# A change to a kernel

A Trainium2 kernel in raw Bass. Each change is traced through the code before it is run; then its result is given, and at the end why.

## The inputs

From the reference program:

~~~python
D_MODEL = 1024
BATCH = 1
SEQ = 256
DEPTH = 2
MEM_LEN = 256
D_RG = 1024
RG_BLOCKS = 4
RG_BLOCK = D_RG // RG_BLOCKS
RG_C = 8.0
CONV_W = 4
D_ML = 1024
ML_HEADS = 4
ML_HEAD_DIM = D_ML // ML_HEADS
ML_CHUNK = 128
D_XA = 1024
XA_HEADS = 4
XA_HEAD_DIM = D_XA // XA_HEADS
N_BRANCH = 3
N_IN = 2 * D_RG + 2 * D_ML + 2 * ML_HEADS + D_XA + N_BRANCH * D_MODEL
D_FF = 3584
N_EXPERTS = 8
TOP_K = 2
MOE_BLOCK = 128
N_DENSE = (DEPTH + 1) // 2
N_MOE = DEPTH // 2
EPS = 1e-6
GRID_W = 64
CTX_LEN = 256
HEAD_DIM = 64
ROPE_BASE = 10000.0
NORM_EPS = 1e-6
NEG_INF = -1e30
Q_BLOCK = 128
DIFF_HEADS = 4
DIFF_WIDTH = DIFF_HEADS * 2 * HEAD_DIM
NA_HEADS = 8
NA_WIDTH = NA_HEADS * HEAD_DIM
NA_MAX_ROWS = 8
NA_COLS = 16
AB_Q_COLS = DIFF_WIDTH + NA_WIDTH
AB_IN = 3 * DIFF_WIDTH + 3 * NA_WIDTH
AB_OUT = DIFF_WIDTH + NA_WIDTH
GQA_HEADS = 16
GQA_KV_HEADS = 4
GQA_GROUP = GQA_HEADS // GQA_KV_HEADS
SWA_WINDOW = 128
C_Q_COLS = GQA_HEADS * HEAD_DIM
C_KV_COLS = GQA_KV_HEADS * HEAD_DIM
def setup_inputs(seed=0):
    out = dict(first_inputs(seed))
    for name, value in second_inputs(seed + 1).items():
        if name != "x":
            out[name + "_2"] = value
    return out
def setup_inputs(seed=0):
    import zlib
    import numpy as np
    out = dict(_drawn_inputs(seed))
    spreads = {}
    factors = {'rg_b_a': 8.0,
     'rg_b_x': 4.862,
     'ml_b_i': 64.0,
     'mem_norm_g': 7.4,
     'norm_g_2': 8.0,
     'diff_lambda_2': 8.0,
     'diff_sub_g_2': 8.0,
     'na_rpb_2': 8.0,
     'attn_sinks_2': 8.0,
     'final_g_2': 32.132}
    for name, (base, spread) in spreads.items():
        noise = np.random.default_rng([zlib.crc32(name.encode()), seed]).standard_normal(out[name].shape)
        drawn = base * np.exp(spread * noise) if base else spread * noise
        out[name] = jnp.asarray(drawn.astype(out[name].dtype))
    for name, factor in factors.items():
        out[name] = (out[name] * factor).astype(out[name].dtype)
    return out
~~~

## The kernel

This version passes the check below. Parts that the changes do not touch are left out, as marked.

~~~python
import itertools
from contextlib import ExitStack
import numpy as np
import concourse.bass as bass
from concourse import mybir
ALU = mybir.AluOpType
ACT = mybir.ActivationFunctionType
F32 = mybir.dt.float32
F32R = mybir.dt.float32r
U32 = mybir.dt.uint32
AX = mybir.AxisListType.X
T = 256
D = 1024
# ... lines 14 to 54 left out
class Engine:
    def __init__(self, ledger, eng, tag, counting):
        self.ledger, self.eng, self.tag, self.counting = ledger, eng, tag, counting
# ... lines 58 to 66 left out
    def wait_ge(self, what, *key):
        what = self.pre + what
        if self.counting:
            return
        n = self.ledger.value[(what,) + key]
        if self.seen.get(what, 0) < n:
            self.eng.wait_ge(self.ledger.sem(what), n)
            self.seen[what] = n
# ... lines 75 to 86 left out
    def wait_for(self, thing):
        n = self.ledger.value[thing]
        if self.seen.get(thing[0], 0) < n:
            self.eng.wait_ge(self.ledger.sem(thing[0]), n)
# ... lines 91 to 124 left out
class Tile:
    def __init__(self, src, kb, nc, split, phase):
        self.src, self.kb, self.nc, self.split, self.phase = src, kb, nc, split, phase
        self.n = self.s = self.key = self.slot = self.turn = self.before = self.after = self.h = self.l = self.raw = self.end = None
class Stage:
    def __init__(self, name, form, evac, w, kb, c0, ncols, src, ready=(), norm=None, n0=0, n=T, **more):
        self.name, self.form, self.evac, self.w, self.kb, self.c0, self.ncols = name, form, evac, w, kb, c0, ncols
        self.src, self.ready, self.norm, self.n0, self.n, self.more = src, ready, norm, n0, n, more
    def items(self, t):
        if self.form == "rows":
            return [2 * t, 2 * t + 1]
        if self.form == "tok":
            tbs = self.more["tbs"]
            return [t * len(tbs) + j for j in range(len(tbs))]
        return list(range(8))
class Rotation:
    def __init__(self):
        self.at, self.had, self.place, self.before, self.held = {}, {}, {}, {}, set()
    def take(self, key, choices, hold=False):
        for _ in choices:
            i = choices[self.at.get(choices, 0) % len(choices)]
            self.at[choices] = self.at.get(choices, 0) + 1
            if i not in self.held:
                break
        else:
            raise RuntimeError("all are held")
        self.place[key], self.before[key] = i, self.had.get(i)
        self.had[i] = key
        if hold:
            self.held.add(i)
    def let(self, key):
        self.held.discard(self.place[key])
FG, BG, ALL = (0, 1, 2, 3), (4, 5, 6, 7), (4, 5, 6, 7, 0, 1, 2, 3)
MOEB = (0, 1, 2, 3, 4, 7)
TMP4 = (0, 1, 2, 3)
class Chain:
    def __init__(self, steps):
        self.steps, self.at = steps, 0.0
COST = {"ada": 1.9, "turned": 0.9, "sub1": 0.43, "rope1": 0.43, "acol": 0.5, "if": 5.8, "router": 6.9, "tt": 0.9}
class Plan:
    def __init__(self, io, mem, v):
        self.io = io
        self.units, self.tiles, self.tile, self.stage = [], [], {}, {}
        self.region, self.phase, self.by_split = [], 0, {}
        self.banks, self.tmp, self.pp, self.pt = Rotation(), Rotation(), Rotation(), Rotation()
        self.heads, self.norms, self.ropes = {}, {}, {}
        self.side, self.live, self.lanes, self.clock = [], [], 2, 0.0
        self.n = {"split": 0, "small": 0}
        self.bgc, self.ppc, self.ptc, self.tmpc, self.tmpg = BG, TMP4, (0, 1), TMP4, TMP4
        self.ready, self.scored = set(), set()
        self.small = {}
        self.ada = [(l, q) for l in range(2) for q in range(12)]
        self.asked, self.unturned, self.copied, self.fill_at, self.late = [], [], None, 0.0, []
        first_order(self)
        second_order(self)
        place_tiles(self.tiles, mem, v)
        place_tiles(self.other[0], mem, v)
        self.units = splits_ahead(self.units, self.tiles, self.tile)
        self.region = splits_ahead(self.region, self.other[0], self.other[1])
    def put(self, *unit, cost=0.0):
        self.units.append(unit)
        self.clock += cost or COST.get(unit[0], 0.0)
    def add_tile(self, key, src, kb, nc, split=True, slot=None, after=()):
        t = Tile(src, kb, nc, split, self.phase)
        t.n, t.key, t.slot, t.after = len(self.tiles), key, slot, after
        if split:
            t.s = self.n["split"]
            self.by_split[t.s] = t
            self.n["split"] += 1
        self.tiles.append(t)
        self.tile[key] = t
        return t
    def weight(self, key, w, i, kb=8, nc=256, split=True, **where):
        return self.add_tile(key, w[i], kb, nc, split, **where)
    def bank(self, key, choices=None, hold=False):
        choices = choices or FG
        if all(i in self.banks.held for i in choices):
            choices = ALL
        self.banks.take(key, choices, hold)
    def swap(self):
        mine = self.tiles, self.tile, self.banks, self.tmp, self.by_split
# ... lines 206 to 212 stand in the diff
    def begin(self, g, t):
        self.stage[g.name] = g
        tile = self.weight((g.name, t), g.w, g.c0 // 256 + t, g.kb)
        for i in g.items(t):
            tile.end = (g.name, i)
    def block(self, g, t, i, after=None, side=None):
        n = T if side is not None else g.n
        parts = (4 if n == 512 else 2) if g.form == "rows" else 1
        if not side:
            self.bank((g.name, i), None, side == 0)
            if g.evac in ("conv_ml", "silu", "gate"):
                self.tmp.take(("tmp", g.name, i), self.tmpg)
        cost = 0.357 * n / 256 * (2 if g.form in ("diag", "dtok") else g.kb) / parts
        for part in range(parts):
            self.put("lin", g.name, t, i, part, parts, side, cost=cost)
            if part == parts - 1 and side != 0:
                self.soon()
                if side == 1:
                    self.banks.let((g.name, i))
                if g.evac in ("conv_rg", "conv_ml"):
                    self.late += [[1, ("cva", g.name, i)], [2, ("cvd", g.name, i)]]
                if g.evac == "branch" and g.more["br"] == 2:
                    self.late += [[1, ("mga", g.more["l"], i)], [2, ("mgd", g.more["l"], i)]]
                if after is not None:
                    after(i)
            self.weave()
    def early(self, tiles):
        for g, t in tiles:
            self.begin(g, t)
            self.put("tile", (g.name, t))
            for i in g.items(t):
                if g.form == "rows":
                    self.block(g, t, i, None, 0)
                elif i % 4 < 2:
                    self.block(g, t, i)
    def rest(self, tiles, after=None):
        for g, t in tiles:
            for i in g.items(t):
                if g.form == "rows":
                    self.block(g, t, i, after, 1)
                elif i % 4 >= 2:
                    self.block(g, t, i)
    def until(self, done, fill=False):
        while not all(x in self.ready for x in done):
            if not self.weave() and not (fill and self.fill()):
                self.clock = max(self.clock, min([c.at for c in self.live] or [0.0])) + 0.01
    def gap(self, us, fill=False):
        end = self.clock + us
        while self.clock < end:
            if not self.weave() and not (fill and self.fill()):
                self.clock += 0.2
    def soon(self, flush=False):
        for x in list(self.late):
            x[0] -= 1
            if x[0] <= 0 or flush:
                self.late.remove(x)
                if isinstance(x[1], tuple):
                    self.put(*x[1])
                else:
                    x[1]()
    def lin_all(self, g, after=None):
        for t in range(g.ncols // 256 if g.form in ("rows", "tok") else 1):
            self.lin(g, t, after)
    def norm(self, name, **spec):
        self.norms[name] = spec
    def squares(self, name, k0, k1):
        self.put("nsq", name, k0, k1)
    def sums(self, name, k0, k1):
        if k0 == 0:
            self.bank(("norm", name), self.bgc, True)
        self.put("nsum", name, k0, k1, cost=0.43 * (k1 - k0))
    def root(self, name):
# ... lines 285 to 297 left out
    def follow(self, name):
        def after(i):
            self.squares(name, i, i + 1)
            if i:
                self.sums(name, i - 1, i)
            if i == 7:
                self.sums(name, 7, 8)
        return after
    def modulation(self, n, slots=None, after=()):
        for _ in range(min(n, len(self.ada))):
            l, q = self.ada.pop(0)
            for j in range(2):
                t = self.weight(("ada", l, q, j), self.io["ada_w"][l], 2 * q + j, split=False,
                                slot=slots.pop(0) if slots else None, after=after)
                t.end = ("ada", l, q)
            self.put("loads", ("ada", l, q, 1))
            self.asked.append((l, q))
    def modulate(self):
        if not self.asked:
            return False
        l, q = self.asked.pop(0)
        self.bank(("ada", l, q), self.bgc, True)
        self.put("ada", l, q)
        self.unturned.append((l, q))
        return True
    def turn_one(self):
# ... lines 324 to 328 left out
        if self.unturned:
            self.copied = self.unturned.pop(0)
            self.put("adac", *self.copied)
            self.banks.let(("ada",) + self.copied)
        return some
    def fill(self):
# ... lines 335 to 338 left out
        if not self.asked:
            self.modulation(1, [0, 1])
        self.fill_at = self.clock + 6.0
        return self.modulate()
    def head(self, name, nk, qbs=2, members=1, bias=False, sub=False, **spec):
        self.heads[name] = dict(nk=nk, qbs=qbs, members=members, bias=bias, sub=sub, **spec)
        u = 0.43 * nk / 256
        def chain():
            if spec["kind"] == "near" and bias:
# ... lines 348 to 350 left out
                t = self.add_tile(("bias", hd), self.io["bias"][hd], 1, 512, split=False, slot=10 + hd % 2,
                                  after=() if hd > 1 else [("ps", "v", f"d0.{i}") for i in range(4)] + [("ps", "v", f"n0.{i}") for i in range(8)])
                t.end = ("s", name, 1, 0)
# ... lines 354 to 422 left out
            if c.at > self.clock:
                continue
            some = True
            wait = next(c.steps, None)
            if wait is None:
                self.live.remove(c)
            else:
                c.at = self.clock + wait
        return some
    def drain(self, lanes=2, fill=False, then=None):
        self.soon(True)
        had, ahead = (self.bgc, self.lanes), 0
        self.bgc, self.lanes = ALL, lanes
        while self.side or self.live:
            if then and not self.side and ahead < NHL:
                ahead += 1
                self.put("tile", then, ahead)
            if not self.weave() and not (fill and self.fill()):
                self.clock = max(self.clock, min(c.at for c in self.live)) + 0.01
        self.bgc, self.lanes = had
RINGS = (NRAW, NRAW + len(RING2), NRAW)
def place_tiles(tiles, mem, v):
    had, turns, n = {}, {}, 0
    for t in tiles:
        m = t.kb * t.nc
        if t.slot is None:
            t.slot = n % RINGS[t.phase]
            n += 1
        t.turn = turns[t.slot] = turns.get(t.slot, 0) + 1
        t.before = had.get(t.slot)
        if t.phase == 1 and t.slot >= NRAW and (t.before is None or t.before.phase == 0):
            t.after = [("p_hi", "mg1", 7), ("lo", "mg1", 3), ("ps", "br2_1", 7)]
        had[t.slot] = t
        t.raw = v.raws[t.slot][:, 0:m].rearrange("p (k n) -> p k n", n=t.nc)
        if t.split:
            t.h, t.l = (mem[x][:, t.s % NHL, 0:m].rearrange("p (k n) -> p k n", n=t.nc) for x in ("WH", "WL"))
def splits_ahead(units, tiles, tile):
    at, need, newest, by_s = {}, {}, -1, []
    for pos, (kind, *args) in enumerate(units):
        if kind == "lin":
            at[args[0], args[2]] = pos
        elif kind in ("ada", "if", "router", "pair"):
            at[(kind, *args)] = pos
        elif kind == "mga" and args[1] == 7:
            at["pair", f"mg{args[0]}"] = pos
        elif kind == "up":
            at["up", args[3], args[0], args[1], args[2]] = pos
        elif kind == "down":
            at["dn", args[2], args[0], args[1]] = pos
        elif kind == "s":
            at["s", args[0], args[1], args[2]] = pos
        elif kind == "kout":
            at[tuple(args)] = pos
    for t in tiles:
        if t.before is not None:
            newest = max(newest, at[t.before.end])
        if t.after:
            newest = max(newest, *(at[x[1:]] if x[0] == "ps" and x[1] != "v" else at["pair", "mg1"] if x[1] == "mg1" else -1 for x in t.after))
        if t.split:
            by_s.append(t)
            need[t.s] = max(newest, at[by_s[t.s - NHL].end] if t.s >= NHL else -1)
    out, made = [], 0
    for pos, u in enumerate(units):
        if u[0] == "tile":
            s = tile[u[1]].s
            ahead = s + (u[2] if len(u) > 2 else NHL)
            while made < min(ahead, len(need)) and (need[made] < pos or made == s):
                made += 1
            u = u[0:2] + (made,)
        out.append(u)
    return out
def first_order(p):
# ... lines 495 to 511 stand in the diff
            return Stage(f"{name}{l}", form, evac, w, 8, c0, ncols, src, l=l, **more)
        x_in, mem_in = dict(norm=f"x{l}"), dict(norm=f"mem{l}")
        rg, ay = L("rg", "rows", "conv_rg", win, 0, D, h, **x_in), L("ay", "rows", "gelu", win, D, D, h, **x_in)
        mu, og = L("mu", "rows", "conv_ml", win, 2 * D, D, h, **x_in), L("og", "rows", "og", win, 3 * D, D, h, **x_in)
        kvK = L("kvK", "rows", "f32", io["w_kv"][l], 0, D, p2, dst="F7", **mem_in)
        kvV = L("kvV", "tok", "vtok", io["w_kv"][l], D, D, p2, tbs=(0, 1), **mem_in)
        q = L("q", "rows", "f32", win, 4 * D, D, h, dst="F2", **x_in)
        if l == 0:
            p.norm("mem0", src="F1", tmp="F2", gain=("mem_norm_g0", 8), dst=p2)
        else:
            p.root("x1")
            p.apply("x1")
            for t in range(3):
                p.lin(kvK, t)
        for t in range(4):
# ... lines 527 to 532 stand in the diff
        p.lin_all(L("rga", "diag", "tanh_r", io["rg_w_a"][l], 0, 256, p1, ready=cv))
        p.lin_all(L("rgx", "diag", "tanh_i", io["rg_w_x"][l], 0, 256, p1, ready=cv))
        p.drain()
        def rg_chain(l=l):
            for k0 in range(0, 8, 2):
                for step, wait in enumerate((7.0, 5.0, 4.0)):
                    p.put("rgc", l, k0, step)
                    yield wait
        p.side.append(Chain(rg_chain()))
        for t in range(3 * l, 4):
            p.lin(kvK, t)
        p.lin_all(kvV)
        p.lin_all(q)
        p.drain()
        p.weight(("if", l), io["w_if"], l, nc=8).end = ("if", l)
        p.bank(("if", l), BG)
        p.put("tile", ("if", l))
        p.put("if", l)
        def rows(l=l):
            for step in range(4):
                p.put("row", l, step)
                yield 6.0
        p.side.append(Chain(rows()))
        for hd in range(4):
            p.head(f"mem{l}.{hd}", 256, kind="mem", hd=hd, l=l)
        p.lanes = 3
        for t in range(4):
            p.lin(og, t)
            p.lin(mu, t)
        p.lanes = 2
        p.drain()
        u = [("cv_lo", f"mu{l}", 7)]
        p.lin_all(L("mq", "diag", "f32", io["ml_w_q"][l], 0, 256, p2, ready=u, dst="F5"))
        p.lin_all(L("mk", "diag", "f32", io["ml_w_k"][l], 0, 256, p2, ready=u, dst="F6"))
        p.put("pair", f"yrg{l}")
        p.lin_all(L("mv", "dtok", "vdtok", io["ml_w_v"][l], 0, 256, p1, ready=u))
        p.put("pair", f"xa{l}")
        started = False
        branches = [(2 * br, gi, wname, pr, pname) for br, (gi, wname, pr, pname) in enumerate(
            ((0, "w_br_rg", p2, "yrg"), (2, "w_br_xa", p1, "xa"), (1, "w_br_ml", p2, "yml")))]
        for br, (_, gi, wname, pr, pname) in enumerate(branches):
            gs = L(f"gate{br}_", "rows", "gate", win, (5 + gi) * D, D, h, gi=gi, **x_in)
            bs = L(f"br{br}_", "rows", "branch", io[wname][l], 0, D, pr, br=br, gate=gs.name,
                   **(dict(norm=f"yml{l}") if br == 2 else dict(ready=[("lo", f"{pname}{l}")])))
            for t in range(4):
                if br == 1 and t == 0:
                    p.side.append(Chain(yml_chain(p, l)))
                p.lin(gs, t)
                if br == 2 and t == 0:
                    p.drain()
                if not started:
                    started = True
                    p.bank(("acol", l), BG)
                    p.put("acol", l)
                    p.ml_done = set()
                    for hd in range(4):
                        p.side.append(Chain(ml_chain(p, l, hd)))
                p.lin(bs, t)
        p.soon(True)
        p.norm(f"f{l}", src="X", tmp="F4", gain=(f"norm_ffn_g{l}", 8), dst=h, of=f"wo{l}")
# ... lines 593 to 599 stand in the diff
                p.put("iota")
        p.root(f"f{l}")
        if l == 0:
            while p.modulate():
                pass
            p.apply("f0")
            p.put("memload", 1)
            p.norm("mem1", src="F1", tmp="F2", gain=("mem_norm_g1", 8), dst=p2)
            p.norm("x1", src="X", tmp="F4", gain=("norm_mix_g1", 8), dst=h, of="ffnc3")
            mem1 = p.normed("mem1")
            def begin():
                p.side.append(Chain(itertools.islice(mem1, 3)))
            def end():
                p.drain()
                p.apply("mem1")
            swiglu_order(p, "ffn", io["ffn_w1"][0], io["ffn_w3"][0], "ffn_w2_0", 3584, h, (p2, p1), dict(norm="f0"), "addx",
                         hooks={3: begin, "end": end}, after=p.follow("x1"))
        else:
            p.apply("f1")
            t = p.weight(("router",), io["router_w"], 0, nc=8, split=False)
            t.end = ("router",)
            p.put("loads", ("router",))
            p.modulation(6)
            p.bank(("router",), BG)
            p.put("router")
            for q_ in (0, 2):
                for tb in range(2):
                    p.bank(("tt", q_, tb))
                    p.put("tt", q_, tb)
            for _ in range(3):
                p.modulate()
            p.bank(("mkT",), BG)
            p.bank(("pos",), BG)
            p.put("slots")
            p.put("ctxload")
            while p.asked:
                p.turn_one()
                p.modulate()
            p.put("tile", ("up", 0, 0, 0, 0))
            while p.turn_one():
                pass
            p.units += experts_order(p, 0)
            p.phase = 2
            p.put("open", 2)
            had = p.tiles, p.tile, p.banks, p.tmp, p.by_split, p.n["split"]
            p.tiles, p.tile, p.banks, p.tmp, p.by_split, p.n["split"] = [], {}, Rotation(), Rotation(), {}, 0
            p.region = experts_order(p, 1)
            p.other = p.tiles, p.tile, p.banks, p.tmp, p.by_split
            p.tiles, p.tile, p.banks, p.tmp, p.by_split, p.n["split"] = had
            p.put("region")
def yml_chain(p, l):
    for hd in range(4):
        while hd not in p.ml_done:
            yield 0.5
        p.put("yml", l, hd)
        yield 1.0
def ml_chain(p, l, hd):
    waits = (3.0, 2.0, 2.0, 1.0, 7.0, 3.0, 5.0)
    for step in range(7):
        if step in (0, 1, 5):
            p.bank(("ml", l, hd, step), p.bgc, step == 1)
        if step == 3:
            p.bank(("ml", l, hd, 3, "n"), p.bgc, True)
            p.bank(("ml", l, hd, 3, "d"), p.bgc, True)
        p.put("ml", l, hd, step, cost=(0.86, 1.72, 0.0, 2.6, 0.0, 0.86, 0.0)[step])
        if step == 2:
            p.banks.let(("ml", l, hd, 1))
        if step == 4:
            p.banks.let(("ml", l, hd, 3, "n"))
            p.banks.let(("ml", l, hd, 3, "d"))
        yield waits[step]
    p.ml_done.add(hd)
def swiglu_order(p, name, w1, w3, w2, f, src, hids, ready, evac, n=T, hooks={}, after=None, **more):
    fb = f // 128
    groups = [(g, min(8, fb - g)) for g in range(0, fb, 8)]
    second = []
    for i, (g, nfb) in enumerate(groups):
        hid = hids[i % len(hids)]
        if i in hooks:
            hooks[i]()
        if second and second[-1].src == hid:
            p.lin_all(second.pop())
        s1 = Stage(f"{name}a{i}", "rows", "silu", w1, 8, g * 128, nfb * 128, src, n=n, **ready)
        s3 = Stage(f"{name}b{i}", "rows", "up", w3, 8, g * 128, nfb * 128, src, n=n, other=s1.name, hid=hid,
                   before=f"{name}c{i - len(hids)}" if i >= len(hids) else None, **ready)
        for t in range(nfb // 2):
            p.lin(s1, t)
            p.lin(s3, t)
            p.turn_one()
        if second:
            p.lin_all(second.pop())
        second.append(Stage(f"{name}c{i}", "rows", evac, p.io[f"{w2}.{i}"], nfb, 0, D, hid, each=s3.name, n=n, **more))
    if "end" in hooks:
        hooks["end"]()
    p.lin_all(second.pop(), after)
def experts_order(p, part):
    io, out = p.io, []
    def put(*u):
        out.append(u + (part,))
# ... lines 699 to 702 left out
    def up(e, j, which):
        t = p.weight(("up", part, e, j, which), io["moe_w1" if which == 0 else "moe_w3"][e], j)
        t.end = ("up", part, e, j, which)
        out.append(("tile", t.key))
        p.bank(t.end, MOEB)
# ... lines 708 to 713 left out
    def down(e, j):
        t = p.weight(("dn", part, e, j), io["moe_w2"][e], j, 2, 1024)
        t.end = ("dn", part, e, j)
# ... lines 717 to 743 left out
def second_order(p):
    io = p.io
    p.put("point", "first")
    p.modulation(2)
    p.put("second")
    p.modulation(2, [12, 13, 14, 15])
    p.norm("c0.0", src="CTX", tmp="G5v", gn=(0, 0, 1), dst="HP", n0=0)
    p.norm("final1", src="X", tmp="G4v", gain=("final_norm_g", 8), dst=None)
    p.norm("x0.0", src="X", tmp="G4v", gn=(0, 0, 0), dst="HP", n0=T)
# ... lines 753 to 760 left out
    p.modulate()
    p.modulate()
# ... lines 763 to 766 left out
    def L(name, form, evac, c0, **more):
        return Stage(name, form, evac, w, 8, c0, 512, "HP", n=512, norm="x0.0", norms=("c0.0", "x0.0"), at=(0, T), **more)
    bq, bk = L("bq", "rows", "f32", 512, dst="G1"), L("bk", "rows", "f32", 2048, dst="G3")
    aq, ak = L("aq", "rows", "f32", 0, dst="G0"), L("ak", "rows", "f32", 1024, dst="G2")
# ... lines 771 to 775 left out
    p.squares("x0.0", 0, 4)
    p.squares("x0.0", 4, 8)
# ... lines 778 to 780 left out
    p.sums("x0.0", 0, 8)
    p.root("x0.0")
    p.put("lam2")
    p.apply("x0.0")
    p.early(first[2:3])
    p.modulate()
    p.modulate()
# ... lines 788 to 822 left out
    p.lin_all(Stage("wab0", "rows", "res", io["w_out_ab"], 8, 0, D, "HP", norm="ab0", gate=(0, 0, 1)), p.follow("c0.1"))
# ... lines 824 to 832 left out
    swiglu_order(p, "g0c", io["ffn_w1_2"][0], io["ffn_w3_2"][0], "ffn_w2_2_0", 2816, "HP", ("HC",), dict(norm="c0.1"), "res",
                 hooks={"end": heads_done}, after=p.follow("c1.0"), gate=(0, 1, 1))
    p.norm("x0.1", src="X", tmp="G4v", gn=(0, 1, 0), dst="HP", n0=0, of="wab1")
    p.until([("ab1", j) for j in range(4)])
    p.root("c1.0")
    wab = Stage("wab1", "rows", "res", io["w_out_ab"], 8, 0, D, "HP", norm="ab1", gate=(0, 0, 0))
    x = p.follow("x0.1")
# ... lines 840 to 842 left out
    p.modulation(2, [12, 13, 14, 15], [("lo", "ab1", 3)])
    p.lin(wab, 2, x)
    p.lin(wab, 3, x)
    p.root("x0.1")
    while p.modulate():
        pass
    p.apply("x0.1")
    p.norm("x1.0", src="X", tmp="G4v", gn=(1, 0, 0), dst="HP", n0=0, of="g0xc2")
    swiglu_order(p, "g0x", io["ffn_w1_2"][0], io["ffn_w3_2"][0], "ffn_w2_2_0", 2816, "HP", ("HD0", "HD1"), dict(norm="x0.1"), "res",
                 after=p.follow("x1.0"), gate=(0, 1, 0))
    w = io["w_in_c"]
    both = dict(norms=("c1.0", "x1.0"), at=(T, 0))
    ck = Stage("ck", "rows", "f32", w, 8, D, 512, "HP", n=512, dst="G5", **both)
    cv = Stage("cv", "tok", "ctok", w, 8, D + 512, 256, "HP", tbs=(0, 1, 2, 3), **both)
    cq = Stage("cq", "rows", "f32", w, 8, 0, D, "HP", dst="Q8", norm="x1.0")
    first = [(cv, 0), (ck, 0), (ck, 1)]
    p.root("x1.0")
    p.early(first[0:2])
    p.apply("x1.0")
# ... lines 862 to 876 left out
    wc = Stage("wc", "kout", "res", io["w_out_c"], 8, 0, D, "HP", norm="co", n0=T, gate=(1, 0, 0))
    p.stage["wc"] = wc
    p.norm("x1.1", src="X", tmp="G4v", gn=(1, 1, 0), dst="HP", n0=0, of="wc")
    x = p.follow("x1.1")
    for i in range(0, 8, 2):
        p.bank(("wc", i), FG, True)
    for j in range(4):
        t = p.weight(("wc", j), wc.w, j, 2, 1024)
        t.end = ("wc", j, 7)
# ... lines 886 to 897 left out
    while p.ada:
        p.modulation(1, [0, 1])
        p.modulate()
# ... lines 901 to 904 left out
    p.root("x1.1")
    p.apply("x1.1")
    p.norm("final2", src="X", tmp="G4v", gain=("final_g2", 8), dst=None, of="g1c2")
    swiglu_order(p, "g1", io["ffn_w1_2"][1], io["ffn_w3_2"][1], "ffn_w2_2_1", 2816, "HP", ("HD0", "HD1"), dict(norm="x1.1"), "res",
                 after=p.follow("final2"), gate=(1, 1, 0))
    p.root("final2")
    p.apply("final2")
def views(mem):
# ... lines 913 to 927 left out
    F, G = mem["F"], mem["G"]
# ... lines 929 to 968 left out
    v.rows = lambda name: P("ml_rows", name)[0:4, :]
    rows = mem["R"][:, 0, :], F[0][:, 5, :], F[0][:, 6, :], mem["R"][:, 1, :], mem["R"][:, 2, :], F[0][:, 7, :]
    v.rw = [r[0:4, :] for r in rows]
# ... lines 972 to 1048 left out
def tensor_program(nc, T_, pe, plan, mem, v):
# ... lines 1050 to 1069 left out
    def lin(name, t, i, part, parts, side=None):
# ... lines 1071 to 1077 left out
        out, norm = PS[:, plan.banks.place[name, i], :], g.norm
# ... lines 1079 to 1081 left out
        if g.form == "rows":
# ... lines 1083 to 1097 left out
        for j, (lh, ll, rh, rl) in enumerate(pairs):
# ... lines 1099 to 1102 left out
            first, end = j == 0 and part == 0, j == len(pairs) - 1 and part == parts - 1
            T_.matmul(out, lh, rh, start=first, stop=False)
            T_.matmul(out, lh, rl, start=False, stop=False)
            last = T_.matmul(out, ll, rh, start=False, stop=end)
# ... lines 1107 to 1132 left out
    def ada(l, q):
        c, b = mem["C32"], plan.banks.place["ada", l, q]
        pe.wait_ge("c_rows")
        pe.freed(plan.banks.before["ada", l, q])
        for j in range(2):
            t = plan.tile["ada", l, q, j]
# ... lines 1139 to 1142 left out
        last.then_inc(*pe.done("ps", "ada", l, q))
    def turned(l, q):
        mrow, out = mem["MROW"], bank(("turn", l, q))
        consts()
        pe.wait_ge("free_d", "ada", l, q)
# ... lines 1148 to 1159 left out
        ps = bank(("s", name, qb, m))[:, 0:spec["nk"]]
# ... lines 1161 to 1214 left out
    def acol(l):
        out = bank(("acol", l))
        pe.wait_ge("rows", l, "m")
# ... lines 1218 to 1220 left out
    def ml(l, hd, step):
        W, F = v.ml_rows(hd), mem["F"]
        if step == 0:
            pe.wait_ge("rows", l, "m")
# ... lines 1225 to 1343 left out
    def region():
        pe.wait_ge("flag")
        flag = pe.eng.value_load(mem["FLAG"][0:1, 0:1], min_val=0, max_val=1)
        had = pe.enter("x_")
        plan.swap()
        with pe.eng.If(flag == 1):
# ... lines 1350 to 1357 left out
    do = {"lin": lin, "kout": kout, "nsum": nsum, "ada": ada, "turned": turned, "s": s, "t": t, "v": vv, "sub1": sub1, "rope1": rope1, "if": iff, "acol": acol,
# ... lines 1359 to 1370 left out
def scalar_program(nc, S, ac, plan, mem, v):
# ... lines 1372 to 1376 left out
    def tile(key, upto):
        while state["split"] < upto:
            t = plan.by_split[state["split"]]
            state["split"] += 1
            if t.s >= NHL:
                ac.wait_ge("ps", *plan.by_split[t.s - NHL].end)
# ... lines 1383 to 1392 left out
    def lam():
# ... lines 1394 to 1425 left out
    def lin(name, t, i, part, parts, side=None):
# ... lines 1427 to 1429 left out
        ps, kind = bank((name, i))[:, 0:g.n], g.evac
# ... lines 1431 to 1433 left out
        elif kind == "conv_rg":
# ... lines 1435 to 1438 left out
        elif kind == "gelu":
            ac.wait_ge("ps", name, i)
            S.activation(F[4][:, i, :], ps, ACT.Gelu_apprx_tanh).then_inc(*ac.done("free_a", name, i))
        elif kind == "tanh_r":
# ... lines 1443 to 1446 left out
            ac.wait_ge("lam")
# ... lines 1448 to 1482 left out
    def cva(name, i):
        g = plan.stage[name]
        if g.evac == "conv_rg":
# ... lines 1486 to 1497 left out
        ps, scale = bank(("s", name, qb, m))[:, 0:nk], SCALE[spec["kind"]]
# ... lines 1499 to 1501 left out
        S.activation(dst, ps, ACT.Exp, bias=st[:, 1:2], scale=scale, accum_out=st[:, 2:3]).then_inc(*ac.done("exp", name, qb, m))
# ... lines 1503 to 1531 left out
    def row(l, step):
# ... lines 1533 to 1535 left out
        elif step == 3:
            ac.wait_ge("rows", l, "m")
# ... lines 1538 to 1594 left out
            ac.wait_ge("top_d", tb)
            w = mem["RT"][:, 16 * 3 + 8 * tb:]
            S.activation(w[:, 1:2], w[:, 0:1], ACT.Exp).then_inc(*ac.done("top_e", tb))
    def tt(q, tb):
        ac.wait_ge("ps", "tt", q, tb)
        ac.wait_ge("ps", "wo1", 7)
        S.activation(v.TTh[:, tb, q * 256:q * 256 + 512], bank(("tt", q, tb)), ACT.Copy).then_inc(*ac.done("tt_hi", q, tb))
    def gather(e_, part):
        for which, dst in enumerate(v.xg(e_)):
            for half in range(2):
                i = 2 * which + half
                ac.wait_ge("ps", "g", part, e_, i)
                if e_ >= 2:
                    ac.wait_ge("ps", "up", part, e_ - 2, 13, 1)
                src = bank(("g", part, e_, i)).rearrange("p (k c) -> p k c", k=4)
                S.activation(dst[:, half * 4:half * 4 + 4, :], src, ACT.Copy).then_inc(*ac.done("free_a", "g", part, e_, i))
    def up(e_, j, which, part):
        if which:
            key = ("tmp", "moe", part, e_, j)
            ac.wait_ge("ps", "up", part, e_, j, 0)
            ac.freed(plan.tmp.before[key])
            S.activation(mem["TMP1"][:, plan.tmp.place[key], :], bank(("up", part, e_, j, 0))[:, 0:256], ACT.Silu).then_inc(
                *ac.done("free_a", "up", part, e_, j, 0))
    def turn(e_, j, part):
        ac.wait_ge("ps", "tr", part, e_, j)
        n = 14 * e_ + j
        if n >= 4:
            ac.wait_ge("ps", "dn", part, (n - 4) // 14, (n - 4) % 14)
        S.activation(v.hs(e_, j)[0], bank(("tr", part, e_, j))[:, 0:256], ACT.Copy).then_inc(*ac.done("hs_hi", part, e_, j))
    def leave(e_, part):
        ac.wait_ge("ps", "dn", part, e_, 13)
        if e_:
            ac.wait_ge("ps", "fin", part, e_ - 1, 3)
        S.activation(v.y[:, 0:512], PS[:, 5, :], ACT.Copy).then_inc(*ac.done("y_a", part, e_))
    def region():
        ac.wait_ge("flag")
        flag = ac.eng.value_load(mem["FLAG"][0:1, 0:1], min_val=0, max_val=1)
        had, kept = ac.enter("x_"), dict(state)
        plan.swap()
        state.update(split=0)
        with ac.eng.If(flag == 1):
            ac.wait_point("region", ("pe", "dve"))
            for kind, *args in plan.region:
                if kind in do:
                    do[kind](*args)
            ac.reach("region_end")
            ac.wait_point("region_end", ("pe", "dve"))
        ac.leave(had)
        plan.swap()
        state.update(kept)
    def second():
        state["phase"] = 9
    def lam2():
        ac.wait_ge("lam2_s")
        S.activation(mem["LVS"][:, 2:4], mem["LVS"][:, 0:2], ACT.Exp).then_inc(*ac.done("lam2_e"))
    do = {"start": start, "lam": lam, "tile": tile, "lin": lin, "nsq": nsq, "nmid": nmid, "napp": napp, "cva": cva, "e": e, "t": t, "v": vv, "sub0": sub0, "sub2": sub2, "rgc": rgc, "row": row,
          "ml": ml, "pair": pair, "yml": yml, "mga": mga, "h2a": h2a, "router": router, "tt": tt, "gather": gather, "up": up, "turn": turn,
          "leave": leave, "region": region, "second": second, "lam2": lam2}
    for kind, *args in plan.units:
        if kind == "point":
            ac.reach(args[0])
        if kind == "region":
            ac.reach("region")
        if kind in do:
            do[kind](*args)
PAIRS = {"xa": ("F2", "p1"), "yrg": ("F3", "p2")}
def norm_begins(eng, plan, name, k0, k1):
    spec = plan.norms[name]
    if spec.get("of"):
        for k in range(k0, k1):
            eng.freed((spec["of"], k))
    if name == "x0":
# ... lines 1667 to 1673 stand in the diff
    elif name == "x1":
        eng.wait_ge("lo", "f0", 3)
    elif name in ("f0", "f1"):
        for hd in range(4):
            eng.wait_ge("ml_y", int(name[1]), hd)
    elif name == "c0.0":
        eng.wait_ge("ctx")
        eng.wait_point("first", ("pe", "dve"))
    elif name == "x0.0":
        eng.wait_ge("nrm", "final1", k1 // 2 - 1)
        eng.wait_ge("ps", "norm", "final1", 8)
    elif name == "c0.1":
        eng.wait_ge("lo", "ab0", 3)
    elif name in ("x0.1", "c1.0"):
        for hd in range(8):
            eng.wait_ge("ps", "v", f"n1.{hd}")
def vector_program(nc, V, dv, plan, mem, v):
    P, C, buf, F, R = v.P, v.C, v.buf, mem["F"], mem["R"]
    PS, X, CTX = mem["PS"], mem["X"], mem["CTX"]
    state = {"split": 0, "phase": 1}
    add, sub, mult, mx, mn, eq = ALU.add, ALU.subtract, ALU.mult, ALU.max, ALU.min, ALU.is_equal
    def bank(key):
        return PS[:, plan.banks.place[key], :]
    def tile(key, upto):
        while state["split"] < upto:
            t = plan.by_split[state["split"]]
            state["split"] += 1
            dv.wait_ge("w_hi", t.s)
            m = t.kb * t.nc
            V.tensor_tensor(mem["WL"][:, t.s % NHL, 0:m], v.raws[t.slot][:, 0:m], mem["WH"][:, t.s % NHL, 0:m].bitcast(F32), sub).then_inc(
                *dv.done("w_lo", t.s))
    def tmp(key, n=T):
        return tmp2(mem, plan.tmp.place[key])[:, 0:n] if state["phase"] == 9 else mem["TMP1"][:, plan.tmp.place[key], 0:n]
    def log1p(e, s, q, half):
        if half == 0:
            dv.turn(V.tensor_scalar(s, e, 2.0, None, add))
            dv.turn(V.reciprocal(q, s))
            dv.turn(V.tensor_tensor(e, e, q, mult))
            dv.turn(V.tensor_tensor(s, e, e, mult))
            dv.turn(V.tensor_scalar(q, s, 1.0 / 17, 1.0 / 15, mult, add))
        for k in ((13, 11, 9), (7, 5, 3, 1))[half]:
            dv.turn(V.tensor_tensor(q, q, s, mult))
            dv.turn(V.tensor_scalar(q, q, 1.0, 1.0 / k, mult, add))
        if half:
            dv.turn(V.tensor_tensor(q, q, e, mult))
            dv.turn(V.tensor_scalar(q, q, 2.0, None, mult))
    def rstd(m, y, u):
        dv.turn(V.reciprocal(u, y))
        dv.turn(V.tensor_tensor(y, u, u, mult))
        dv.turn(V.tensor_tensor(y, y, m, mult))
        dv.turn(V.tensor_scalar(y, y, -0.5, 1.5, mult, add))
        dv.turn(V.tensor_tensor(y, y, u, mult))
    def start():
        V.memset(mem["C32"][:, :, :], 0.0).then_inc(*dv.done("c_zero"))
    def lam():
        lam = P("rg_lambda", 0, 16)
        e, s, q = (mem["TMP1"][:, 0, 32 * i:32 * i + 16] for i in range(3))
        dv.wait_ge("par")
        dv.turn(V.tensor_scalar(e, lam, -1.0, None, mult))
        V.tensor_tensor(e, e, lam, mn).then_inc(*dv.done("lam_e"))
        for l in range(2):
            for name, w in ((f"rg_b_a{l}", 8), (f"rg_b_x{l}", 8), (f"b_merge{l}", 24)):
                last = V.tensor_scalar(P(name, 0, w), P(name, 0, w), 0.5, None, mult)
        last.then_inc(*dv.done("half"))
        dv.wait_ge("lam_x")
        log1p(e, s, q, 0)
        log1p(e, s, q, 1)
        dv.turn(V.tensor_scalar(e, lam, -1.0, 0.0, mult, mx))
        dv.turn(V.tensor_tensor(q, q, e, add))
        V.tensor_scalar(mem["LAMS"][:, :], q, -2.0, None, mult).then_inc(*dv.done("lam"))
    def nmid(name):
        m, y, u = (R[:, i, :] for i in range(3))
        dv.wait_ge("ps", "norm", name, 8)
        V.tensor_scalar(m, bank(("norm", name))[:, 0:T], 1.0 / D, EPS, mult, add).then_inc(*dv.done("norm_m", name))
# ... lines 1748 to 1784 left out
    def lin(name, t, i, part, parts, side=None):
        g = plan.stage[name]
        if part == parts - 1 and side != 0:
            ps, kind = bank((name, i))[:, 0:g.n], g.evac
# ... lines 1789 to 1803 left out
            elif kind == "conv_rg":
# ... lines 1805 to 1845 left out
    def cvd(name, i):
        g, u = plan.stage[name], v.pair["p1"]
        if g.evac == "conv_rg":
# ... lines 1849 to 1857 left out
    def adac(l, q):
        dv.wait_ge("ps", "ada", l, q)
        V.tensor_copy(mem["MROW"][:, :], bank(("ada", l, q))).then_inc(*dv.done("free_d", "ada", l, q))
    def turned(l, q):
        dv.wait_ge("ps", "turn", l, q)
        ps = bank(("turn", l, q))[:, 0:8].rearrange("p (n s) -> p n s", s=2)
# ... lines 1864 to 1932 left out
    def row(l, step):
        rw = v.rw
        if step == 0:
# ... lines 1936 to 1938 left out
            V.tensor_scalar(rw[0], ps[0:4, 0:T], v.rows(2 * l), None, add)
            V.tensor_scalar(rw[1], ps[0:4, T:2 * T], v.rows(2 * l + 1), None, add).then_inc(*dv.done("free_d", "if", l))
# ... lines 1941 to 1948 left out
        else:
# ... lines 1950 to 1955 left out
            V.tensor_tensor(rw[4], rw[2], rw[3], add).then_inc(*dv.done("rows", l, "m"))
# ... lines 1957 to 2027 left out
        rt, ps, idx, gates, mk = mem["RT"], bank(("router",)), mem["IDX"], mem["GT"], mem["MK"]
# ... lines 2029 to 2049 left out
        ps, fl = bank(("mkT",)), mem["RT"][0:1, 64:66]
# ... lines 2051 to 2057 left out
        ps = bank(("pos",))
# ... lines 2059 to 2109 left out
    def region():
        dv.wait_ge("flag")
        flag = dv.eng.value_load(mem["FLAG"][0:1, 0:1], min_val=0, max_val=1)
# ... lines 2113 to 2115 left out
        with dv.eng.If(flag == 1):
# ... lines 2117 to 2143 left out
    do = {"start": start, "lam": lam, "tile": tile, "lin": lin, "nmid": nmid, "napp": napp, "cvd": cvd, "adac": adac, "turned": turned, "e": e,
# ... lines 2145 to 2154 left out
def sync_program(nc, SP, sp, plan, mem, v):
    io, F = plan.io, mem["F"]
    state = {"sent": 0, "phase": 1}
    def load(t):
# ... lines 2159 to 2163 left out
        else:
            sp.wait_ge("ps", *was.end)
        for thing in t.after:
# ... lines 2167 to 2182 left out
    def memload(l):
        if l:
            sp.wait_ge("ml_y", 0, 2)
            sp.wait_ge("ml_y", 0, 3)
            sp.wait_ge("ps", "ada", 0, 5)
# ... lines 2188 to 2200 left out
    def region():
        sp.wait_ge("flag")
        flag = sp.eng.value_load(mem["FLAG"][0:1, 0:1], min_val=0, max_val=1)
        had, kept = sp.enter("x_"), dict(state)
        plan.swap()
        with sp.eng.If(flag == 1):
# ... lines 2207 to 2213 left out
    do = {"start": start, "memload": memload, "iota": iota, "ctxload": ctxload, "second": second, "open": opened, "region": region, "tile": tile, "loads": loads}
# ... lines 2215 to 2220 left out
def build(nc, io):
    with ExitStack() as ctx:
# ... lines 2223 to 2273 left out
        def _(eng):
            sync_program(nc, nc.sync, Engine(ledger, eng, "sp", False), plan, mem, v)
        @block.tensor
        def _(eng):
            tensor_program(nc, nc.tensor, Engine(ledger, eng, "pe", False), plan, mem, v)
        @block.scalar
        def _(eng):
            scalar_program(nc, nc.scalar, Engine(ledger, eng, "act", False), plan, mem, v)
        @block.vector
        def _(eng):
            vector_program(nc, nc.vector, Engine(ledger, eng, "dve", False), plan, mem, v)
# ... lines 2285 to 2307 left out
def lay_out(x):
# ... lines 2309 to 2325 left out
    rows = np.zeros((128, 4), np.float32)
    for l in range(2):
        rows[0:4, 2 * l], rows[0:4, 2 * l + 1] = x["ml_b_i"][l], x["ml_b_f"][l]
    par["ml_rows"] = rows
# ... lines 2330 to 2344 left out
    out = {
        "par": np.concatenate([par[n] for n, _ in VECS], 1), "cst": cst, "causal": causal, "cst2": cst2, "iota": iota,
# ... lines 2347 to 2349 left out
        "w_in": np.stack([packed(np.concatenate([w[:, :4096], w[:, 4104:]], 1)) for w in x["w_in"]]),
        "w_if": np.concatenate([packed(w[:, 4096:4104], nc=8) for w in x["w_in"]]),
# ... lines 2352 to 2361 left out
    for n in ("ffn_w2", "ffn_w2_2"):
        for l, w in enumerate(x[n]):
            for i, r in enumerate(range(0, w.shape[0], 1024)):
                part = w[r:r + 1024]
                out[f"{n}_{l}.{i}"] = packed(part, part.shape[0] // 128)
    return {n: np.ascontiguousarray(a) for n, a in out.items()}
def kernel(**inputs):
# ... lines 2369 to 2372 left out
    io = {n: nc.dram_tensor("in_" + n.replace(".", "_"), a.shape, mybir.dt.from_np(a.dtype), kind="ExternalInput").ap() for n, a in arrays.items()}
    io["out"] = nc.dram_tensor("out_0", (D, T), F32, kind="ExternalOutput").ap()
    build(nc, io)
    r = _run(nc, [{"in_" + n.replace(".", "_"): a for n, a in arrays.items()}], core_ids=[0])
    return np.ascontiguousarray(r.results[0]["out_0"].T).reshape(1, T, D)
~~~

## The check

Each version is built for the chip and then run in the instruction-level simulator with its race detector on. The run must end, and the outputs must be finite and agree with the reference within bounds. A version can fail by a data race, a semaphore race, a deadlock, NaN or inf, wrong values, a read of memory that it has not written, or a refusal by the build. The simulator fills memory that was never written with NaN and refuses most reads of bytes that still belong to an earlier tile.

## Change 1, to the kernel above

~~~diff
--- before.py
+++ after.py
@@ -206,7 +206,8 @@
         self.tiles, self.tile, self.banks, self.tmp, self.by_split = self.other
         self.other = mine
     def lin(self, g, t, after=None):
-        self.begin(g, t)
+        if (g.name, t) not in self.tile:
+            self.begin(g, t)
         self.put("tile", (g.name, t))
         for i in g.items(t):
             self.block(g, t, i, after)
@@ -495,17 +496,20 @@
     io = p.io
     h, p1, p2 = "h", "p1", "p2"
     p.put("start")
-    p.modulation(3, [8, 4, 5, 6, 7, 3])
+    rg0, ay0 = (Stage(n, "rows", evac, io["w_in"][0], 8, c, D, h, l=0, norm="x0") for n, evac, c in (("rg0", "conv_rg", 0), ("ay0", "gelu", D)))
+    p.begin(rg0, 0)
+    p.modulation(1, [8, 5])
+    p.begin(ay0, 0)
+    p.begin(rg0, 1)
     p.norm("x0", src="X", tmp="F4", gain=("norm_mix_g0", 8), dst=h)
     p.squares("x0", 0, 4)
     p.squares("x0", 4, 8)
     p.sums("x0", 0, 8)
+    p.put("tile", ("rg0", 0), 1)
     p.root("x0")
-    for _ in range(3):
-        p.modulate()
+    p.modulate()
     p.apply("x0")
     p.put("memload", 0)
-    p.put("lam")
     for l in range(2):
         win = io["w_in"][l]
         def L(name, form, evac, w, c0, ncols, src, **more):
@@ -527,6 +531,8 @@
             p.lin(rg, t)
             p.turn_one()
             p.lin(ay, t)
+            if l == 0 and t == 2:
+                p.put("lam")
             if l == 0 and t == 1:
                 p.side.append(Chain(p.normed("mem0")))
         cv = [("cv_lo", f"rg{l}", 7)]
@@ -593,7 +599,7 @@
         wo = L("wo", "rows", "addx", io["w_out"][l], 0, D, p1, norm=f"mg{l}")
         for t in range(4):
             p.lin(wo, t, p.follow(f"f{l}"))
-            if t == 1 and l == 0:
+            if t == 3 and l == 0:
                 p.modulation(3, [8, 4, 5, 6, 9, 3], [("ps", f"br2_{l}", 7)])
             if t == 1 and l == 1:
                 p.phase = 1
@@ -1667,7 +1673,6 @@
         eng.wait_ge("x")
     elif name == "mem0":
         eng.wait_ge("mem", 0)
-        eng.wait_ge("ps", "ada", 0, 2)
     elif name == "mem1":
         eng.wait_ge("mem", 1)
         eng.wait_ge("lo", "xa0")
~~~

### Trace

**Step 1. The hunks in order.**
- `Plan.lin`: `begin` is skipped when `(g.name, t)` is already in `self.tile`. This touches tile numbering, split numbering and `p.stage`.
- Start of `first_order`: two `Stage` objects, `rg0` and `ay0`, are made early, and three weight tiles are begun early. `modulation(3, [8,4,5,6,7,3])` becomes `modulation(1, [8,5])`. Three `modulate()` calls become one. A `"tile"` unit for `("rg0",0)` with look-ahead 1 goes in before `root("x0")`. `put("lam")` leaves this place.
- Loop over t: `lam` is put at l = 0, t = 2. It uses `TMP1[:, 0, ...]`, `LAMS` and the semaphores `lam_e`, `half`, `lam`.
- wo loop: `modulation(3, [8,4,5,6,9,3], ...)` for l = 0 moves from t = 1 to t = 3.
- `norm_begins`: the wait of `mem0` on `("ps","ada",0,2)` is removed.

**Step 2. Tile order after the guard.** The old order of splits was (rg0,0), (ay0,0), (rg0,1), (ay0,1), giving s = 0, 1, 2, 3. Now `begin(rg0,0)` gives s = 0 and automatic slot 0. The two ada tiles take slots 8 and 5 with `split=False`, so they consume neither s nor the automatic counter. `begin(ay0,0)` gives s = 1, slot 1, and `begin(rg0,1)` gives s = 2, slot 2. In the loop, `lin(rg,0)`, `lin(ay,0)` and `lin(rg,1)` skip `begin`; `lin(ay,1)` begins s = 3. `weight` is passed `g.c0 // 256 + t`: 0, 4, 1, the same indices as before. The order is unchanged.

**Step 3. Are the early stages the same as those of `L`?** `L` builds `Stage("rg0","rows",evac,win,8,0,D,h,l=0,norm="x0")`; the new generator gives the same name, form, evac, w, kb, c0, ncols, src, `l` and norm. `n` and `ready` stay at their defaults in both. `tile.end` is set inside `begin` to the last row block, (rg0,1) for t = 0. Nothing differs.

**Step 4. The extra `"tile"` unit.** In `splits_ahead`, s = 0 and `u[2]` = 1, so `ahead` = 1. `need[0]` is -1 because `before` is None and s < NHL, so `made` becomes 1. ScalarE and VectorE split tile 0 there. The later unit for the same key has `made` ≥ 1 already and goes on to NHL. The loops `while state["split"] < upto` do not repeat tile 0, and VectorE waits on `w_hi` for it. Closed by those loops.

**Step 5. `lam` later.** Who needs its results? `tanh_r` has `ac.wait_ge("lam")`, and `rga` comes after all four t. The halved biases `rg_b_a`, `rg_b_x` and `b_merge` belong to the diag and gate stages, which also follow. The scratch in `TMP1[:, 0, ...]`: `block` takes a tmp only for `conv_ml`, `silu` and `gate`, none of which is issued before t = 2 in layer 0. No conflict is visible. The ScalarE `lam` body is left out.

**Step 6. The removed wait of `mem0`.** It covered reads of raw slots by `ada(0,0..2)`. The slot views (`v.raws`) are left out, so whether slot 8 overlaps F1 or F2 cannot be told. Keeping the wait would have been bad in itself: (0,2) is no longer computed at this point. That raises the question of which other waits name a fixed ada index.

**Step 7. The ada indices by hand.** `self.ada` starts as (0,0), (0,1), ..., (0,11), (1,0), ..., and `modulation` pops from the front.
Before the change: 3 at the start pop (0,0), (0,1), (0,2), and 3 in wo0 pop (0,3), (0,4), (0,5). The last index before the FFN of layer 0 is (0,5).
After it: 1 at the start pops (0,0). wo0 still asks for 3 and pops (0,1), (0,2), (0,3). The loop `while p.modulate(): pass` after `root("f0")` empties `asked`, with (0,3) the last. The next printed call is `p.modulation(6)` in the `else` branch for l = 1, after the router load. It pops (0,4) to (0,9).

**Step 8. Who names (0,5)?** `sync_program.memload`: `if l:` then `sp.wait_ge("ml_y", 0, 2)`, `sp.wait_ge("ml_y", 0, 3)`, `sp.wait_ge("ps", "ada", 0, 5)`. No hunk touches it. The unit `p.put("memload", 1)` comes right after the layer-0 modulate loop and `p.apply("f0")`, before `swiglu_order(p, "ffn", ...)`. So it now waits for an ada two groups further on than any yet issued.

**Step 9. Can anything issue (0,5) earlier?** `modulation` is also reached from `fill()`, but `fill()` needs `fill=True` in `until`, `gap` or `drain`, and every `drain` in `first_order` uses the default False. `swiglu_order` calls `turn_one()`; a few of its lines are left out, but the printed ones take only from `unturned`. The first-order body is otherwise printed whole. The key does exist in the ledger, because (0,5) is computed later, so this is a wait on a future increment and not a missing key. `wait_ge` skips only if `seen` has reached n, and SP has seen no later `ps` value.

**Step 10. Following the wait.** SP stops at `memload(1)`. The `ps` increment for (0,5) comes from the TensorE instruction `ada(0,5)`, which sits behind all the `ffn` linears and layer 1 up to and including the router. Those need their weight tiles, and the printed `load(t)` lives in `sync_program`. SP may have sent a few tiles ahead, but `ffn` alone has 28 `a`/`b` tiles plus the `c` tiles, and a reused slot is refilled only by SP itself. The ring cannot hold them all. The tiles of (0,5) also come after `memload` in SP's order. So SP waits for TensorE, and TensorE waits for a load that SP has not issued. The cycle is closed on every schedule.

**Step 11. The move from t = 1 to t = 3 in wo0.** The tiles carry `after` = `("ps","br2_0",7)`, already issued by then, and `modulate` still follows. It does not change the count of 3.

**Step 12. Weighing.** The early tiles, the extra split and the later `lam` hold on the printed lines. The dropped `mem0` wait is undecided because the slot map is not shown. The stale wait on `ada 0,5` is certain and schedule-independent: four ada groups are issued before the FFN, and the wait needs the sixth. The forecast is a hang of SP at `memload(1)`, with TensorE starving in the layer-0 FFN.

Verdict before the run: it deadlocks (chance of passing: 4 in 100).

### Result

The version deadlocked.

~~~text
DeadlockException: Deadlock detected!
simulate(): machine quiescent with 24 timeline(s) still parked — deadlock:
  core 0 I-191: parked on SemWait { wait: SyncWait { sync_type: semaphore, id: 100, ant_name: Some("s_ps"), wait_mode: sem_ge_imm, wait_value: Some(510), wait_reg: None }, receive_overhead_ns: 0 }
  core 0 I-37526: parked on SemWait { wait: SyncWait { sync_type: semaphore, id: 183, ant_name: Some("s_land2"), wait_mode: sem_ge_imm, wait_value: Some(336), wait_reg: None }, receive_overhead_ns: 8 }
  core 0 I-43437: parked on SemWait { wait: SyncWait { sync_type: semaphore, id: 104, ant_name: Some("s_w_hi"), wait_mode: sem_ge_imm, wait_value: Some(63), wait_reg: None }, receive_overhead_ns: 7 }
[cut]
~~~

## Trying a fix

Steps 7 to 10 found it: `memload(1)` waits for `ada 0,5`, most likely the wait for `s_ps` 510. `s_w_hi` 63 is the split of the first FFN tile, and `s_land2` is likely its load. The message is cut. Asking for five groups in wo0 supplies (0,5) and restores the later counts.

~~~diff
--- before.py
+++ after.py
@@ -601,5 +601,5 @@
             p.lin(wo, t, p.follow(f"f{l}"))
             if t == 3 and l == 0:
-                p.modulation(3, [8, 4, 5, 6, 9, 3], [("ps", f"br2_{l}", 7)])
+                p.modulation(5, [8, 4, 5, 6, 9, 3, 8, 4, 5, 6], [("ps", f"br2_{l}", 7)])
             if t == 1 and l == 1:
                 p.phase = 1
~~~

One group at the start plus five in wo0 issue (0,5) before `memload(1)`, whose wait then again covers every read of these slots. The second use of slots 8, 4, 5, 6 waits through `was.end`, and `splits_ahead` counts it in `newest`. Later groups keep their indices. The new risk is five held banks: `bank` falls back to `ALL`, and `swiglu_order` turns them one by one. Left-out lines of `turn_one` could still object, but a pass is likelier. Chance of passing: 76 in 100.

The patched version passed the check.

The pass confirms that this patch, with six groups before `memload(1)`, ends the hang, and that no race shows; the patched version was not run on a chip. It cures the fault with no added wait in `memload`. The tiles of (0,4) and (0,5) reuse slots 8, 4, 5, 6, so their loads wait for (0,1) and (0,2). No run tested the `bank` fallback or the dropped `mem0` wait alone.

## Why change 1 failed

A wait that names a fixed item is met only if that item is issued without needing anything that stands behind the wait. The rule comes from the code and the message. Before the change, 3 + 3 requests put (0,5) ahead of `p.put("memload", 1)`, and that protected `memload`.

A chip would hang too: the Trainium skill on debugging hangs lists unsatisfiable semaphore waits as a cause.

The trace in hindsight. Steps 7 and 8 decided it and hold: the count of popped ada groups set against the fixed index in `memload`. Step 10 reached the cycle by way of "The ring cannot hold them all"; the result is tighter. Layer 0 has 62 split tiles before its FFN, and the wait for `s_w_hi` 63 is for the next one, so likely not even the first ffn tile had landed. Step 6 rested on left-out slot views and stayed open; the patched version also lacks the `mem0` wait, with the slots `[8, 5]` unchanged, and passes. Step 5 left the ScalarE `lam` body unseen; the patched version keeps `lam` at t = 2. The guard, early tiles and extra `"tile"` unit of steps 2 to 4 also stand there.

To carry over. When a change alters how many items a shared queue hands out at each point, search every engine program for waits that name a fixed item, and recount whether that item can still be issued without needing anything that stands behind the wait.
